# A change to a kernel

A Trainium2 kernel in raw Bass. Each change is traced through the code before it is run; then its result is given, and at the end why.

## The inputs

From the reference program:

~~~python
D_MODEL = 1024
BATCH = 1
SEQ = 1024
DEPTH = 2
HEAD_DIM = 64
Q_HEADS = 8
KV_HEADS = 2
GROUP = Q_HEADS // KV_HEADS
ATTN_WIDTH = Q_HEADS * HEAD_DIM
KV_WIDTH = KV_HEADS * HEAD_DIM
WINDOW = 128
BLOCK = 128
POOL_WIDTH = D_MODEL - ATTN_WIDTH
POOL_WINDOWS = (2, 4, 8, 16)
POOL_GROUPS = len(POOL_WINDOWS)
POOL_GC = POOL_WIDTH // POOL_GROUPS
EVEN_IN = ATTN_WIDTH + 2 * KV_WIDTH + ATTN_WIDTH + POOL_WIDTH + POOL_WIDTH
EVEN_MIX = ATTN_WIDTH + POOL_WIDTH
CONV_WIDTH = D_MODEL
CONV_K = 31
ODD_IN = 3 * CONV_WIDTH
EPS = 1e-6
NEG = -1e30
N_EVEN = (DEPTH + 1) // 2
N_ODD = DEPTH // 2
DEPTH_2 = 1
N_META = 16
D_MIX = D_MODEL
D_ATTN = D_MIX // 2
N_ATTN_HEADS = D_ATTN // HEAD_DIM
D_CONV = D_MIX - D_ATTN
N_CONV_GROUPS = D_CONV // HEAD_DIM
CONV_WIDTH_2 = 3
D_FF = 4 * D_MODEL
Q_BLOCK = 128
EPS_2 = 1e-5
NEG_INF = -1e30
D_IN_PROJ = 3 * D_ATTN + N_ATTN_HEADS + 3 * D_CONV
_drawn_inputs = setup_inputs
def setup_inputs(seed=0):
    out = dict(first_inputs(seed))
    for name, value in second_inputs(seed + 1).items():
        if name != "x":
            out[name + "_2"] = value
    return out
def setup_inputs(seed=0):
    import zlib
    import numpy as np
    out = dict(_drawn_inputs(seed))
    spreads = {}
    factors = {'a_sinks': 3.003,
     'c_ln_b': 3.596,
     'norm_mix_g_2': 3.249,
     'out_norm_g_2': 40.784,
     'norm_mlp_g_2': 12.432,
     'final_norm_g_2': 19.163}
    for name, (base, spread) in spreads.items():
        noise = np.random.default_rng([zlib.crc32(name.encode()), seed]).standard_normal(out[name].shape)
        drawn = base * np.exp(spread * noise) if base else spread * noise
        out[name] = __import__('jax').numpy.asarray(drawn.astype(out[name].dtype))
    for name, factor in factors.items():
        out[name] = (out[name] * factor).astype(out[name].dtype)
    return out
~~~

## The kernel

This version passes the check below. Parts that the changes do not touch are left out, as marked.

~~~python
from contextlib import ExitStack
import concourse.bass as bass
from concourse import mybir
ALU = mybir.AluOpType
ACT = mybir.ActivationFunctionType
AX = mybir.AxisListType
F32 = mybir.dt.float32
F32R = mybir.dt.float32r
BF16 = mybir.dt.bfloat16
I32 = mybir.dt.int32
P = 128
S = 1024
D = 1024
KD = D // P
NB = S // P
HALF = 512
HD = 64
HEADS = 8
GROUP = 4
META = 16
# ... lines 21 to 24 left out
TAPS = 31
# ... lines 26 to 33 left out
C_IN2 = C_OUT1 + KD
C_OUT2 = C_IN2 + 25
C_MLP = C_OUT2 + KD
FG = 4
NG = DF // (FG * P)
C_END = C_MLP + 2 * NG * FG
# ... lines 40 to 47 stand in the diff
ORDER0 = [*range(GB0), *range(GA0, GA0 + 4), *range(GB0, GA0)]
WORDER = [C_IN0 + n for n in ORDER0]
P_OUT0 = (len(WORDER), len(WORDER) + KD)
WORDER += 2 * list(range(C_OUT0, C_IN1))
P_IN1A = len(WORDER)
WORDER += [C_IN1 + 3 * g + n for g in GLU_ORDER for n in (1, 0)]
P_IN1B = len(WORDER)
# ... lines 55 to 63 left out
P_GATEB = len(WORDER)
WORDER += [C_IN1 + 3 * g + 2 for g in range(KD)]
P_IN2A = len(WORDER)
# ... lines 67 to 134 left out
X_IN0, X_OUT0, X_IN1, X_OUT1, X_IN2, X_MLP = 0, (8, 16), (24, 32), (40, 56), (48, 64), 72
G_PRE0, G_POST0, G_PRE1, G_POST1, G_DWB, G_LNG, G_LNB, G_MIX, G_OUTN, G_MLP = range(10)
NGAIN = 10
NW = 3
N_PRE0, N_MLP = range(2)
H_POST0, H_PRE1, H_LN, H_POST1, H_MIX = range(5)
# ... lines 141 to 146 left out
class Signal:
    def __init__(self, sem):
        self.sem = sem
        self.n = 0
    def by(self, ins):
        self.n += 1
        ins.then_inc(self.sem, 1)
        return self.n
def pieces(lo, hi):
    while lo < hi:
        end = min(hi, (lo // HALF + 1) * HALF)
        yield lo, end
        lo = end
def build(nc, x, meta, weights, gains, taps, pool_w, pool_scale, conv_w, b_f, sinks, final_g, out):
    with ExitStack() as ctx:
# ... lines 162 to 172 left out
        X = fixed("X", [P, KD, S])
        o_xh = top[0]
        o_xl = o_xh + KD * L * 4
        XHM = fixed("XHM", [P, KD, L], F32R)
        XLM = fixed("XLM", [P, KD, L], F32R)
# ... lines 178 to 192 left out
        GAINS = fixed("GAINS", [P, NGAIN, KD])
# ... lines 194 to 219 left out
        G1 = at("G1", [P, KD, TAPS - 1 + S], area)
# ... lines 221 to 224 left out
        TAPW = at("TAPW", [P, KD, TAPS], area + 74688)
# ... lines 226 to 260 left out
        XSH = at("XSH", [P, 4, HALF], o_xh, F32R)
        XSL = at("XSL", [P, 4, HALF], o_xh + 8192, F32R)
        XKH = at("XKH", [P, 4, S], o_xh + 16384, F32R)
# ... lines 264 to 273 left out
        STAGE = at("STAGE", [P, 4, HALF], area + 24576)
# ... lines 275 to 305 left out
        OSQ = at("OSQ", [P, D], o_xh + 45056)
        PS = ctx.enter_context(nc.psum_tensor("PS", [P, 8 * HALF], F32))
# ... lines 308 to 315 left out
        def bank(b, n=1):
            return PS[:, b * HALF:(b + n) * HALF]
# ... lines 318 to 330 left out
        x_split = sem("x_split")
# ... lines 332 to 338 left out
        step = Signal(sem("vector_step"))
# ... lines 340 to 363 left out
        h_new = [sem("x_new_a"), sem("x_new_b")]
        h_scaled = [sem("x_scaled_a"), sem("x_scaled_b")]
        cf_ready = [sem("cf_ready_a"), sem("cf_ready_b")]
# ... lines 367 to 375 left out
        group_ready = sem("group_ready")
# ... lines 377 to 489 left out
        BANKS = ({1: 2, 2: 2, 5: 4, 3: 4, 6: 5, 7: 6, 4: 6}, {1: 3, 2: 3, 5: 1, 3: 1, 6: 7, 7: 0, 4: 0})
# ... lines 491 to 502 left out
        def acc(j, q):
# ... lines 504 to 539 left out
        def taps_of(h):
            return [*range(1, TAPS), 0] if h == 0 else list(range(TAPS))
# ... lines 542 to 545 left out
        def wait_freed(eng, job):
            n = JOB[job]
            eng.wait_ge(bank_free[n % 4], n // 4 + 1)
# ... lines 549 to 566 left out
        def _(sp):
# ... lines 568 to 584 left out
            def extended(c):
# ... lines 586 to 591 left out
                for e in range(2):
                    own, first = slice(HD * e, HD * (e + 1)), HD * (1 - e)
# ... lines 594 to 608 left out
            def max_rows(h):
                e = h % 2
                first = HD * (1 - e) + 2
# ... lines 612 to 683 left out
            sp.wait_ge(t_sum, SUMS.index((3, 3)) + 1)
# ... lines 685 to 696 left out
            def load_op(gr, r):
                if gr >= 1:
                    sp.wait_ge(a_hi, highs_done(TILES.index((gr - 1, r)), 0))
# ... lines 700 to 765 left out
        def _(pool):
            made = Signal(consts)
            def const(ins):
                pool.wait_ge(made.sem, made.by(ins))
# ... lines 770 to 808 left out
            def init(ins):
                pool.wait_ge(inited.sem, inited.by(ins))
            def ones_and_zeros(t, e):
                first = HD * (1 - e)
                t = t[first:first + HD, :]
# ... lines 814 to 816 left out
            def init_extended(r):
                for e in range(2):
                    first = HD * (1 - e)
                    init(g.memset(KE[r][e][:, L:LP].bitcast(F32), 0.0))
                    init(g.memset(KE[r][e][first:first + HD, :].bitcast(F32), 1.0))
# ... lines 822 to 824 left out
                if e == 1:
                    init(ones_and_zeros(QM[e], e))
            def initialized(n):
                g.memset(SMALL[:, 95:96], 0.0).then_inc(ext_init, 1)
                pool.wait_ge(ext_init, 1 + n)
# ... lines 830 to 837 stand in the diff
                (c, h), part = TAP_GROUPS[b // 6], b % 6
                for i in range(TAP_BATCH[part], TAP_BATCH[part + 1]):
                    j = taps_of(h)[i]
                    g.tensor_scalar(diagonal(b, i - TAP_BATCH[part]), IDENT[:], TAPW[:, c, j:j + 1], None, ALU.mult)\
                        .then_inc(diag_ready, 1)
            def add_tap(n):
                h, i = n // (TAPS - 1), n % (TAPS - 1) + 1
                pool.wait_ge(tap_product, TAPS * h + i + 1)
                if i >= 2:
# ... lines 847 to 854 stand in the diff
            def high_c1(n):
                made(n - 2, 2)
                g.dma_start(WH[:, C1[n % 2], :], weights[FF1[2 * n]]).then_inc(w_hi[C1[n % 2]], 16)
            def low_c1(n):
                u = C1[n % 2]
# ... lines 860 to 870 left out
            def sums(n):
# ... lines 872 to 874 left out
                if n == 1:
                    pool.wait_ge(x_kept, 16 * (4 + 2 * KD))
                    pool.wait_ge(t_sum, SUMS.index((3, 3)) + 1)
                g.tensor_tensor(t[:, 0, :], c2[:, 0:HALF], c2[:, HALF:], ALU.add).then_inc(ff_sum, 1)
# ... lines 879 to 952 left out
            def sums_v(i):
# ... lines 954 to 961 left out
                g.tensor_tensor(t[:, 0], raw[:, 1, :, 0, :], raw[:, 1, :, 1, :], ALU.add).then_inc(ff_sum, 1)
# ... lines 963 to 994 left out
            for j in range(FG - 1):
                pool.wait_ge(evacuated, accumulated(NC - FG + j, 2))
                g.tensor_tensor(acc(j, 2), acc(j, 2), acc(j, 1), ALU.add).then_inc(ff_sum, 1)
                pool.wait_ge(evacuated, accumulated(NC - FG + j, 3))
                pool.wait_ge(ff_took, TAKES + 5 * j + 4)
                g.tensor_tensor(acc(j, 3), acc(j, 3), acc(j, 6), ALU.add).then_inc(ff_sum, 1)
        @block.tensor
        def _(pe):
# ... lines 1003 to 1018 left out
            def chunk(p, x_ready, meta=False, hooks=None):
# ... lines 1020 to 1022 left out
                first = p < P_OUT0[0]
                pe.wait_ge(evacuated, max(use - 2, USE0) if first else use - 1)
                for k in range(KD):
                    for hook in (hooks or {}).get(k, ()):
                        hook()
                    pe.wait_ge(x_split, x_ready + k + 1)
# ... lines 1029 to 1037 left out
            def half_job(p, job, x_ready=None, hooks=()):
# ... lines 1039 to 1043 left out
                for k in range(KD):
# ... lines 1045 to 1047 left out
                    if x_ready is not None:
                        pe.wait_ge(x_split, x_ready + k + 1)
# ... lines 1050 to 1052 left out
            def front_job(p, job, before, x_ready=None, hooks=()):
# ... lines 1054 to 1059 left out
                for k in range(KD):
# ... lines 1061 to 1063 left out
                    if x_ready is not None:
                        pe.wait_ge(x_split, x_ready + k + 1)
# ... lines 1066 to 1108 left out
            def block0():
# ... lines 1110 to 1141 left out
                def beside(t, part):
                    n = 2 + 2 * t + part
                    if n < 4 * KD:
                        gate_steps(n // KD, (n % KD,))
                    else:
                        pool_mix(n - 4 * KD)
# ... lines 1148 to 1159 left out
                def keys_down(t):
# ... lines 1161 to 1163 left out
                    first = 1 if t < 2 else 0
# ... lines 1165 to 1169 left out
                def values(t):
                    n, half = divmod(t, 2)
                    first = 1 if n == 0 else 0
# ... lines 1173 to 1175 left out
                    for j in range(GROUP):
                        for h in range(first, 2):
                            m = nc.tensor.matmul(bank(6)[:, j * HD:(j + 1) * HD], PT0[:, 2 * j + h, :],
                                                 VT0[:, n - 1 + h, half * HD:(half + 1) * HD],
                                                 start=h == first, stop=h == 1)
# ... lines 1181 to 1191 left out
                for t in range(UNITS0):
                    if t + 1 < UNITS0:
                        scores(t + 1)
                    beside(t, 0)
                    keys_down(t)
                    beside(t, 1)
                    values(t)
                    if t >= 1:
                        turn(t - 1)
                turn(UNITS0 - 1)
# ... lines 1202 to 1209 stand in the diff
                        pe.wait_ge(group_ready, TAP_GROUPS.index((c, h)) + 1)
                    else:
                        pe.wait_ge(cf_ready[h], CONV_GROUPS[h].index(c) + 1)
                    m = nc.tensor.matmul(bank(5), ONES[:], G1[:, c, conv_out(h)], start=i == 0, stop=i == KD - 1,
                                         skip_group_check=True)
                if end == KD:
                    m.then_inc(mu_sum, 1)
            def run_taps(b):
                n, part = divmod(b, 6)
                c, h = TAP_GROUPS[n]
                if part == 0:
                    pe.wait_ge(x_split, (X_IN1[1], X_IN2[0])[h] + KD)
                    wait_freed(pe, (N_A, c, h))
                    if n >= 1:
                        pe.wait_ge(group_ready, n)
                pe.wait_ge(diag_ready, TAPS * n + TAP_BATCH[part + 1])
                for i in range(TAP_BATCH[part], TAP_BATCH[part + 1]):
                    j = taps_of(h)[i]
                    m = nc.tensor.matmul(bank(6), diagonal(b, i - TAP_BATCH[part]),
                                         G1[:, c, h * HALF + j:(h + 1) * HALF + j], start=i == 0, stop=i == TAPS - 1,
                                         skip_group_check=True)
                m.then_inc(taps_run, 1)
# ... lines 1232 to 1248 left out
            def in1():
                for i in range(2 * KD):
                    hooks = {0: ((4, lambda: half_sum(1, H_POST0)),),
                             4: ((5, lambda: half_sum(1, H_PRE1)),)}.get(i, ())
                    half_job(P_IN1A + i, ((N_B, N_A)[i % 2], GLU_ORDER[i // 2], 0), X_IN1[0] if i == 0 else None, hooks)
                    if i == 0:
# ... lines 1255 to 1266 stand in the diff
                for i in range(6):
                    hooks = {3: ((4, lambda: half_sum(0, H_LN)),), 4: ((2, lambda: half_wide(0, H_LN)),)}.get(i, ())
                    half_job(P_IN1C + i, ((N_A, N_B)[LAST_GLU[i][1]], LAST_GLU[i][0], 1), None, hooks)
            def out1_in2():
                for k in range(KD):
                    half_job(P_OUT1A + k, (OUT1, k, 0), X_OUT1[0] if k == 0 else None)
                for k in range(KD):
# ... lines 1274 to 1283 stand in the diff
                              X_IN2[0] if c == 0 else None, hooks)
                    if c == 4:
                        mean1(1, 0, KD)
                for k in range(KD):
                    half_job(P_OUT1B + k, (OUT1, k, 1), X_OUT1[1] if k == 0 else None)
                for c in range(4):
                    hooks = {0: ((6, lambda: half_sum(1, H_POST1)),), 3: ((KD + 1, lambda: half_sum(1, H_MIX)),)}.get(c, ())
                    key_job(P_KA + c, (IN2, 17 + c, 0), (IN2, 16 + c if c else 6, 0), hooks)
                    if c == 0:
                        half_wide(1, H_POST1)
                half_wide(1, H_MIX)
                for i, c in enumerate((*range(8), *range(17, 21))):
                    half_job(P_IN2B + i, (IN2, c, 1), X_IN2[1] if i == 0 else None)
# ... lines 1297 to 1337 left out
            def scores(n):
                h, half, tiles, width, first, last = unit2(n)
# ... lines 1340 to 1359 left out
            def values(n):
                h, half, tiles, width, first, last = unit2(n)
# ... lines 1362 to 1431 left out
            def product(n, q):
# ... lines 1433 to 1441 left out
                elif q == 2:
                    if n < 2:
                        pe.wait_ge(evacuated, USE_MLP)
                    else:
                        pe.wait_ge(ff_copied, COPIES.index((n, 1)) + 1)
# ... lines 1447 to 1588 left out
        def _(act):
            for t, src in ((GAINS, gains), (PSCALE, pool_scale), (CONVW, conv_w), (BF, b_f),
                           (SINKS, sinks), (PW, pool_w)):
                act.dma_start(t[:], src).then_inc(small_in, 16)
# ... lines 1593 to 1595 left out
            def hi(k, src, gain):
                nc.scalar.activation(XH[:, k, :], src, ACT.Copy, scale=GAINS[:, gain, k:k + 1]).then_inc(x_hi, 1)
            def half_hi(h, k, src):
                nc.scalar.activation(XH[:, k, tokens(h)], src, ACT.Copy).then_inc(x_hi, 1)
            def half_square(h, e, k, src):
# ... lines 1601 to 1605 left out
                nc.scalar.activation(dst, src, ACT.Square).then_inc(h_squared[h], 1)
# ... lines 1607 to 1610 left out
            def square(n, k, src, sq=SQ):
# ... lines 1612 to 1615 left out
                nc.scalar.activation(sq[:, k % 2, :], src, ACT.Square).then_inc(squared, 1)
# ... lines 1617 to 1640 left out
            for t in range(UNITS0):
# ... lines 1642 to 1644 left out
                if t < 2:
                    for j in range(GROUP):
                        ins = nc.scalar.copy(PT0[:, 2 * j + 1, :], bank(4, 2)[:, (2 * j + 1) * P:(2 * j + 2) * P])
                else:
                    ins = nc.scalar.copy(PT0[:].rearrange("p a b -> p (a b)"), bank(4, 2))
                ins.then_inc(pt0_copied, 1)
# ... lines 1651 to 1656 left out
            for h in range(2):
                for k in range(KD):
                    if h == 0 and k == 0:
                        act.wait_ge(ya_ready, UNITS0)
                    if h == 1 and k == 0:
                        act.dma_start(TAPW[:], taps).then_inc(taps_in, 16)
# ... lines 1663 to 1671 left out
            def new_squares(h, e, ks):
                for k in ks:
                    act.wait_ge(h_new[h], KD * (e == H_MIX) + k + 1)
# ... lines 1675 to 1680 left out
            def tap_products(p):
                while made[0] < 2 * TAPS:
# ... lines 1683 to 1686 left out
                    tap, col = TAPW[:, ADD_GROUP, j:j + 1], G1[:, ADD_GROUP, h * HALF + j:(h + 1) * HALF + j]
                    if i == 0:
                        wait_freed(act, (N_A, ADD_GROUP, h))
                        act.wait_ge(h_sum[1], H_PRE1 + 1)
                        if h == 1:
                            act.wait_ge(tap_added, TAPS - 1)
                        nc.scalar.activation(SSUMH[1], col, ACT.Identity, scale=tap,
                                             bias=GAINS[:, G_DWB, ADD_GROUP:ADD_GROUP + 1]).then_inc(tap_product, 1)
                    else:
                        if i >= 3:
                            act.wait_ge(tap_added, (TAPS - 1) * h + i - 2)
                        nc.scalar.activation(SQH[:, 1, i % 2, :], col, ACT.Copy, scale=tap).then_inc(tap_product, 1)
# ... lines 1699 to 1704 left out
            act.wait_ge(x_split, X_OUT0[1] + KD)
            for k in range(KD):
                half_out(0, OUT0, H_POST0, k)
                if k == 1:
                    act.wait_ge(meta_in, 16)
                    act.wait_ge(astep.sem, astep.by(nc.scalar.activation(XMT, XMT, ACT.Square,
# ... lines 1711 to 1715 left out
                if k == 6:
                    act.wait_ge(turned, 2)
                    for n in range(KD):
                        ins = nc.scalar.activation(XHM[:, n, 0:META], bank(7)[:, n * META:(n + 1) * META], ACT.Copy,
                                                   scale=GAINS[:, G_MIX, n:n + 1])
                    ins.then_inc(m_hi, 1)
# ... lines 1722 to 1749 left out
            def group_out(n):
                c, h = TAP_GROUPS[n]
                act.wait_ge(taps_run, 6 * (n + 1))
                nc.scalar.activation(G1[:, c, conv_out(h)], bank(6), ACT.Identity,
                                     bias=GAINS[:, G_DWB, c:c + 1]).then_inc(group_ready, 1)
# ... lines 1755 to 1758 left out
            def mid_squares(h, ks):
                for k in ks:
                    act.wait_ge(cf_mid[h], k + 1)
                    half_square(h, H_LN, k, G1[:, k, conv_out(h)])
            def gated_hi(h, between=()):
                for k in range(KD + 1):
# ... lines 1765 to 1767 left out
                    if k < KD:
                        act.wait_ge(cn_ready[h], k + 1)
                        if k >= 2:
                            act.wait_ge(x_split, X_OUT1[h] + k - 1)
                        nc.scalar.activation(bank(GATED_BANKS[h][k % 2]), G1[:, k, conv_out(h)], ACT.Silu,
                                             bias=GAINS[:, G_LNB, k:k + 1]).then_inc(cn_silu[h], 1)
                    if k == 1:
                        act.wait_ge(y1_ready[h], 1)
                        half_hi(h, 0, bank(GATED_BANKS[h][0]))
                    for at_k, run in between:
                        if at_k == k:
                            run()
# ... lines 1780 to 1787 stand in the diff
                tap_products(P_GATEA + g)
            mid_squares(0, range(4))
            sigmoid_b(1, 5)
            tap_products(P_IN1C)
            mid_squares(0, range(4, KD))
            sigmoid_b(1, 6)
# ... lines 1794 to 1797 left out
            def gate_b(g):
                silu_gate(1, g)
                tap_products(P_GATEB + g)
            for k in range(KD):
                half_out(0, OUT1, H_POST1, k)
                tap_products(P_OUT1A + k)
            half_root(0, H_POST1)
# ... lines 1805 to 1808 left out
            new_squares(0, H_MIX, range(4, KD))
            gate_b(3)
            half_root(0, H_MIX)
            gate_b(4)
            scaled_hi(0, H_MIX, range(4))
            gate_b(5)
# ... lines 1815 to 1821 stand in the diff
                nc.scalar.copy(dst[:, 0:LA], ring(job)[:, 0:LA])
                freed_by(nc.scalar.copy(dst[:, LA:LA + LB], beyond(c)), job)
            def back_copy(c, dst):
                job = (IN2, c, 1)
# ... lines 1826 to 1832 stand in the diff
                    assert made[0] == 2 * TAPS
                    mid_squares(1, range(KD))
            half_root(1, H_LN)
            gated_hi(1)
            for k in range(KD):
                half_out(1, OUT1, H_POST1, k)
            half_root(1, H_POST1)
# ... lines 1840 to 1855 left out
            def value_taken(n):
# ... lines 1857 to 1860 left out
                if g < 2:
                    out = VX[:, 4 * g:4 * g + 4, c, :].rearrange("p a (b d) -> p a b d", b=3)[:, :, 0:3:2, :]
                    src = bank(6 + n % 2).rearrange("p (a b d) -> p a b d", a=4, b=2)
                else:
                    out = VX[0:META, NB, c, :].rearrange("p (b d) -> p b d", b=3)[:, 0:3:2, :]
                    src = bank(6 + n % 2)[0:META, 0:P].rearrange("p (b d) -> p b d", b=2)
                nc.scalar.activation(out, src, ACT.Copy).then_inc(v2_taken, 1)
            for c in range(4):
# ... lines 1869 to 1874 left out
                if c == 1:
                    act.wait_ge(evacuated, USE[C_IN2 + I_F] + 1)
                    z, e = T2[0][0:8, :], T2[1][0:8, :]
                    for f, s, b in ((ACT.Abs, 1.0, 0.0), (ACT.Exp, -1.0, 0.0), (ACT.Ln, 1.0, 1.0)):
                        ins = nc.scalar.activation(e, z if f == ACT.Abs else e, f, scale=s, bias=b)
                        if f == ACT.Ln:
                            ins.then_inc(f_log, 1)
                        else:
                            act.wait_ge(astep.sem, astep.by(ins))
# ... lines 1884 to 1904 left out
            def weights_of(n):
                h, half, tiles, width, first, last = unit2(n)
# ... lines 1907 to 1964 left out
            def gained_hi(k):
                act.wait_ge(t_sum, SUMS.index((1, k)) + 1)
                nc.scalar.activation(TH[1][:, k, :], TS[1][:, k, :], ACT.Copy).then_inc(x_hi, 1)
            for i, k in enumerate(OUT2):
                act.wait_ge(evacuated, USE[C_OUT2 + i] + 1)
                act.dma_start(HKEPT[:, k, :], X[:, k, :]).then_inc(x_kept, 16)
                dst, src = (XSH[:, k, :], X[:, k, 0:HALF]) if k < 4 else (XKH[:, k - 4, :], X[:, k, :])
                nc.scalar.activation(dst, src, ACT.Copy, scale=GAINS[:, G_MLP, k:k + 1]).then_inc(x_hi, 1)
# ... lines 1973 to 1975 left out
                if k < 4:
                    act.wait_ge(x_split, x_low(0, k))
                    act.wait_ge(x_kept, 16 * (4 + KD + i + 1))
                    act.wait_ge(squared, KD * N_MLP + i + 1)
                    nc.scalar.activation(X[:, k, :], X[:, k, :], ACT.Copy,
                                         scale=GAINS[:, G_MLP, k:k + 1]).then_inc(x_gained, 1)
                    gained_hi(k)
            act.wait_ge(psum_full, USE_MLP)
            def sums_hi(i):
                for part in range(2):
                    act.wait_ge(t_sum, SUMS.index((i, 2 * part + 1)) + 1)
                    two = slice(2 * part, 2 * part + 2)
                    nc.scalar.activation(TH[i][:, two, :], TS[i][:, two, :], ACT.Copy).then_inc(x_hi, 1)
            def weights_hi(n):
                if n == 1:
                    act.wait_ge(x_split, x_low(0, KD - 1))
# ... lines 1992 to 2006 left out
            def square_kept(n, t):
# ... lines 2008 to 2010 left out
                if t != R12:
                    act.wait_ge(squared, KD * (N_MLP + 1) + SQUARED.index((n, t)) + 1)
# ... lines 2013 to 2070 left out
            for b in range(NB):
# ... lines 2072 to 2075 left out
                ins = nc.scalar.activation(OSQ[:], out_slot(b), ACT.Square, accum_out=r)
                act.wait_ge(astep.sem, astep.by(ins))
# ... lines 2078 to 2081 left out
        def _(dve):
            def then(ins):
                dve.wait_ge(step.sem, step.by(ins))
            def lo(x_ready, k, src, gain):
                dve.wait_ge(x_hi, x_ready + k + 1)
                v.scalar_tensor_tensor(out=XL[:, k, :], in0=src, scalar=GAINS[:, gain, k:k + 1], in1=XH[:, k, :].bitcast(F32),
                                       op0=ALU.mult, op1=ALU.subtract).then_inc(x_split, 1)
            def half_lo(h, x_ready, k, src):
                dve.wait_ge(x_hi, x_ready[h] + k + 1)
                v.tensor_tensor(XL[:, k, tokens(h)], src, XH[:, k, tokens(h)].bitcast(F32),
                                ALU.subtract).then_inc(x_split, 1)
            def half_add(h, e, k):
                dve.wait_ge(h_squared[h], KD * e + k + 1)
                if k >= 2:
                    dve.wait_ge(h_added[h], (KD - 1) * e + k - 1)
                so_far = bank(SQ_BANK[h, e])
                v.tensor_tensor(so_far if k < KD - 1 else SSUMH[h], so_far, SQH[:, h, k % 2, :],
                                ALU.add).then_inc(h_added[h], 1)
# ... lines 2100 to 2102 left out
            def add_square(n, k, sq=SQ, ssum=SSUM):
# ... lines 2104 to 2108 left out
                v.tensor_tensor(ssum[:], sq[:, 0, :] if k == 1 else ssum[:], sq[:, k % 2, :],
                                ALU.add).then_inc(sq_added, 1)
# ... lines 2111 to 2130 left out
            for c in range(U0 + 4):
                dve.wait_ge(psum_full, USE0 + c + 1)
                v.tensor_tensor(P0[:, c, :], slot0(c), RB[:], ALU.mult).then_inc(evacuated, 1)
# ... lines 2134 to 2136 left out
            def windows(g):
# ... lines 2138 to 2147 left out
                v.scalar_tensor_tensor(out=P0[:, U0 + g, w:], in0=PAD[a][:, 16 + w:], scalar=1.0 / w,
                                       in1=P0[:, U0 + g, w:], op0=ALU.mult, op1=ALU.subtract).then_inc(pooled, 1)
# ... lines 2150 to 2152 left out
            for c in range(4):
                windows(c)
                dve.wait_ge(psum_full, USE0 + 10 + c + 1)
                v.tensor_tensor(P0[:, GA0 + c, :], slot0(10 + c), RB[:], ALU.mult).then_inc(evacuated, 1)
# ... lines 2157 to 2160 left out
            def take_gate(g):
                use = USE0 + 14 + g
                dve.wait_ge(psum_full, use + 1)
                v.tensor_tensor(P0[:, GB0 + g, :], slot(1), RB[:], ALU.mult).then_inc(evacuated, 1)
            def mixed(g):
# ... lines 2166 to 2168 left out
                v.scalar_tensor_tensor(out=gb, in0=mix_bank(g), scalar=PSCALE[:, g:g + 1], in1=gb,
                                       op0=ALU.mult, op1=ALU.mult).then_inc(pool_taken, 1)
            def maxima0(t):
# ... lines 2172 to 2179 left out
                for j in range(GROUP):
                    ins = v.tensor_tensor_reduce(SS0[:, t % 2, j, k0:], slot(0)[:, j * 2 * P + k0:(j + 1) * 2 * P],
# ... lines 2182 to 2189 left out
            def output0(t):
# ... lines 2191 to 2201 left out
                for j in range(GROUP):
                    ins = v.tensor_scalar(YT0[:, t % 2, j * HD:(j + 1) * HD], bank(6)[:, j * HD:(j + 1) * HD],
                                          SMALL[:, 56 + j:57 + j], None, ALU.mult)
                ins.then_inc(yt0_ready, 1)
            def gate0(t):
# ... lines 2207 to 2211 left out
                v.tensor_tensor(ga, bank(7)[:, 0:2 * P].rearrange("p (a b) -> p a b", a=2), ga,
                                ALU.mult).then_inc(ya_ready, 1)
# ... lines 2214 to 2225 left out
            for h in range(2):
                for k in range(KD):
                    if h == 0 and k in (1, 3):
                        mixed(2 + k // 2)
                    if h == 0 and k >= 4:
                        dve.wait_ge(pool_taken, k - 3)
# ... lines 2232 to 2238 stand in the diff
                    if k == 0:
                        dve.wait_ge(h_wide[h], e + 1)
                    wait_freed(dve, (stage, k, h))
                    y, x_ = YG[:, k, tokens(h)], X[:, k, tokens(h)]
# ... lines 2243 to 2250 stand in the diff
            def scaled_lo(h, e, x_ready, gain, ks):
                n = KD * (e == H_MIX)
                for k in ks:
                    if k == 0:
                        dve.wait_ge(h_wide[h], e + 1)
                        dve.wait_ge(h_new[h], n + KD)
                    if k < KD:
                        if k >= 2:
                            dve.wait_ge(x_split, x_ready[h] + k - 1)
                        v.scalar_tensor_tensor(out=bank(SCALED_BANKS[h, e][k % 2]), in0=X[:, k, tokens(h)],
                                               scalar=GAINS[:, gain, k:k + 1], in1=bank(4 + h), op0=ALU.mult,
                                               op1=ALU.mult).then_inc(h_scaled[h], 1)
                    if k >= 1:
                        half_lo(h, x_ready, k - 1, bank(SCALED_BANKS[h, e][(k - 1) % 2]))
            def glu(h, i):
                g = GLU_ORDER[i]
                wait_full(dve, (N_A, g, h))
# ... lines 2268 to 2288 stand in the diff
                    if k == 6 and between is not None:
                        between()
                    y = G1[:, k, conv_out(h)]
                    v.scalar_tensor_tensor(out=y, in0=bank(5), scalar=-1.0 / D, in1=y, op0=ALU.mult,
                                           op1=ALU.add).then_inc(cf_mid[h], 1)
                    if k >= 2:
                        half_add(h, H_LN, k - 1)
                half_add(h, H_LN, KD - 1)
            def normed(h, between=None):
                dve.wait_ge(h_wide[h], H_LN + 1)
                dve.wait_ge(cf_mid[h], KD)
                for k in range(KD + 2):
                    if k < KD:
                        y = G1[:, k, conv_out(h)]
                        v.scalar_tensor_tensor(out=y, in0=y, scalar=GAINS[:, G_LNG, k:k + 1], in1=bank(4 + h),
                                               op0=ALU.mult, op1=ALU.mult).then_inc(cn_ready[h], 1)
                    if 1 <= k <= KD:
# ... lines 2306 to 2308 left out
                        v.tensor_tensor(y, y, YG[:, k - 1, tokens(h)], ALU.mult).then_inc(y1_ready[h], 1)
# ... lines 2310 to 2314 left out
            for k in range(1, KD):
                half_add(0, H_POST0, k)
                if k == 4:
# ... lines 2318 to 2321 left out
                    v.tensor_scalar(XMT, XMT, r, None, ALU.mult).then_inc(m_scaled, 1)
                if k == 6:
                    dve.wait_ge(m_hi, 1)
                    for n in range(KD):
                        ins = v.scalar_tensor_tensor(out=XLM[:, n, 0:META], in0=bank(7)[:, n * META:(n + 1) * META],
                                                     scalar=GAINS[:, G_MIX, n:n + 1], in1=XHM[:, n, 0:META].bitcast(F32),
                                                     op0=ALU.mult, op1=ALU.subtract)
                    ins.then_inc(m_split, 1)
            half_inverse(0, H_POST0)
            add_output(0, OUT0, H_POST0, G_POST0, range(4))
            half_add(1, H_POST0, 1)
            add_output(0, OUT0, H_POST0, G_POST0, range(4, KD))
            half_add(0, H_PRE1, 6)
            half_add(0, H_PRE1, 7)
            half_add(1, H_POST0, 2)
            half_inverse(0, H_PRE1)
            half_add(1, H_POST0, 3)
            half_add(1, H_POST0, 4)
            scaled_lo(0, H_PRE1, X_IN1, G_PRE1, range(5))
            half_add(1, H_POST0, 5)
            scaled_lo(0, H_PRE1, X_IN1, G_PRE1, range(5, KD + 1))
            half_add(1, H_POST0, 6)
            half_add(1, H_POST0, 7)
            half_inverse(1, H_POST0)
            dve.wait_ge(taps_in, 16)
            add_output(1, OUT0, H_POST0, G_POST0, range(4))
            glu(0, 0)
            add_output(1, OUT0, H_POST0, G_POST0, range(4, KD))
            half_add(1, H_PRE1, 6)
            half_add(1, H_PRE1, 7)
            glu(0, 1)
            half_inverse(1, H_PRE1)
# ... lines 2354 to 2413 stand in the diff
            normed(1, lambda: front_product(3))
            for k in range(1, KD):
                half_add(1, H_POST1, k)
            half_inverse(1, H_POST1)
            add_output(1, OUT1, H_POST1, G_POST1, range(KD))
            half_add(1, H_MIX, 6)
            half_add(1, H_MIX, 7)
            half_inverse(1, H_MIX)
            wait_freed(dve, (IN2, 20, 0))
            scaled_lo(1, H_MIX, X_IN2, G_MIX, range(KD + 1))
            def take_long(c, dst, add=None):
# ... lines 2425 to 2427 left out
                if add is None:
                    then(v.tensor_copy(dst[:, 0:MA], a))
                    v.tensor_copy(dst[:, MA:], b).then_inc(evacuated, 1)
                else:
                    then(v.tensor_scalar(dst[:, 0:MA], a, add, None, ALU.add))
                    v.tensor_scalar(dst[:, MA:], b, add, None, ALU.add).then_inc(evacuated, 1)
# ... lines 2434 to 2439 left out
            for c in range(4):
# ... lines 2441 to 2449 left out
                v.tensor_tensor(CU[:, c, META:], slot(use), t, ALU.mult).then_inc(evacuated, 1)
# ... lines 2451 to 2453 left out
            def heads_conv(c):
                dve.wait_ge(hn_root, c + 1)
                then(v.reciprocal(Q2[:, c, :], Q2[:, c, :]))
                v.scalar_tensor_tensor(out=CU[:, c, META:], in0=CU[:, c, META:], scalar=GAINS[:, G_OUTN, 4 + c:5 + c],
                                       in1=Q2[:, c, :], op0=ALU.mult, op1=ALU.mult).then_inc(yc_ready, 1)
# ... lines 2459 to 2485 left out
            def max_part(h, i):
# ... lines 2487 to 2493 left out
                if i == NB - 1:
                    dve.wait_ge(m2_part, NB * (h + 1))
                    then(v.tensor_tensor(SMALL[:, 27:28], SMALL[:, 27:28], SMALL[:, 28:29], ALU.max))
                    v.tensor_scalar(SMALL[:, 32:40], SMALL[:, 20:28], -1.0, None, ALU.mult).then_inc(m2_neg, 1)
# ... lines 2498 to 2538 left out
            def scaled(c):
                dve.wait_ge(hn_inv, 4 * (c + 1))
                dve.wait_ge(o2_taken, 4 * (c + 1))
                v.scalar_tensor_tensor(out=Q2[:, c, :], in0=Q2[:, c, :], scalar=GAINS[:, G_OUTN, c:c + 1],
                                       in1=K2[:, c, 0:S], op0=ALU.mult, op1=ALU.mult).then_inc(y2_ready, 1)
# ... lines 2544 to 2589 left out
            def gained_lo(k):
                dve.wait_ge(x_hi, x_high(1, k))
                v.tensor_tensor(TL[1][:, k, :], TS[1][:, k, :], TH[1][:, k, :].bitcast(F32),
                                ALU.subtract).then_inc(x_split, 1)
            def operand_lo(k):
                dve.wait_ge(x_hi, x_high(0, k))
                dst, src, high = ((XSL[:, k, :], X[:, k, 0:HALF], XSH[:, k, :]) if k < 4 else
                                  (XKL[:, k - 4, :], X[:, k, :], XKH[:, k - 4, :]))
                v.scalar_tensor_tensor(out=dst, in0=src, scalar=GAINS[:, G_MLP, k:k + 1], in1=high.bitcast(F32),
                                       op0=ALU.mult, op1=ALU.subtract).then_inc(x_split, 1)
            def third(k):
                v.scalar_tensor_tensor(out=TS[3][:, k, :], in0=X[:, k + 4, HALF:], scalar=GAINS[:, G_MLP, k + 4:k + 5],
                                       in1=X[:, k, HALF:], op0=ALU.mult, op1=ALU.subtract).then_inc(t_sum, 1)
            def second(k):
                dve.wait_ge(t_sum, SUMS.index((3, k)) + 1)
                v.tensor_tensor(TS[2][:, k, :], TS[3][:, k, :], X[:, k, 0:HALF], ALU.add).then_inc(t_sum, 1)
# ... lines 2606 to 2653 left out
            def take_product(n, t):
# ... lines 2655 to 2660 left out
                if t == U2:
                    made(6)
                    dve.wait_ge(ff_copied, COPIES.index((n, 1)) + 1)
                    ins = v.tensor_tensor(SUM2[:], SUM2[:], from_bank(6), ALU.add)
                elif t == U3:
# ... lines 2666 to 2669 left out
                    ins = v.tensor_tensor(SUM3[:], SUM2[:], from_bank(7), ALU.add)
                elif t == C22:
                    made(5)
                    took(U3)
                    ins = v.tensor_tensor(from_bank(6), SUM3[:], from_bank(5), ALU.add)
                elif t == C11:
                    dve.wait_ge(ff_copied, COPIES.index((n, 2)) + 1)
                    ins = v.tensor_tensor(from_bank(2), STAGE[:, n, :], bank(BANKS[n][1]), ALU.add)
                elif t == C21:
                    made(4)
                    ins = v.tensor_tensor(from_bank(4), SUM2[:], from_bank(4), ALU.add)
                elif t == C12:
                    made(3)
                    ins = v.tensor_tensor(from_bank(3), SUM2[:], from_bank(3), ALU.add)
                else:
# ... lines 2685 to 2695 left out
                    ins = v.scalar_tensor_tensor(out=rows_of(n, q), in0=from_bank({R11: 2, R22: 6, R21: 4, R12: 3}[t]),
# ... lines 2697 to 2719 left out
            def accumulate(c, n):
# ... lines 2721 to 2723 left out
                src = bank(BANK2[qs[0]], len(qs))
# ... lines 2725 to 2858 left out
~~~

## The check

Each version is built for the chip and then run in the instruction-level simulator with its race detector on. The run must end, and the outputs must be finite and agree with the reference within bounds. A version can fail by a data race, a semaphore race, a deadlock, NaN or inf, wrong values, a read of memory that it has not written, or a refusal by the build. The simulator fills memory that was never written with NaN and refuses most reads of bytes that still belong to an earlier tile.

## Change 1, to the kernel above

~~~diff
--- before.py
+++ after.py
@@ -40,8 +40,8 @@
 Q0, K0, V0, U0, GB0, GA0 = 0, 4, 5, 6, 10, 14
 OUT0, IN1, OUT1, IN2 = "out0", "in1", "out1", "in2"
 N_A, N_B, N_G = "a", "b", "gate"
-CONV_GROUPS = ((0, 1, 2, 3, 6, 7), (0, 1, 2, 3, 6, 7))
-TAP_GROUPS = ((4, 0), (4, 1))
+CONV_GROUPS = ((4, 0, 1, 2, 3, 6, 7), (0, 2, 1, 3, 7, 6))
+TAP_GROUPS = ((4, 1),)
 ADD_GROUP = 5
 GLU_ORDER = (4, 5, 0, 1, 2, 3, 6, 7)
 TAP_BATCH = (0, 6, 11, 16, 21, 26, TAPS)
@@ -830,8 +830,6 @@
             def diagonals(b):
                 if b == 0:
                     pool.wait_ge(taps_in, 16)
-                    pool.wait_ge(h_new[0], KD)
-                if b == 6:
                     pool.wait_ge(h_new[0], 2 * KD)
                 if b >= 2:
                     pool.wait_ge(taps_run, b - 1)
@@ -847,8 +845,7 @@
                     pool.wait_ge(tap_added, n)
                 dst = SSUMH[1] if i < TAPS - 1 else G1[:, ADD_GROUP, conv_out(h)]
                 g.tensor_tensor(dst, SSUMH[1], SQH[:, 1, i % 2, :], ALU.add).then_inc(tap_added, 1)
-            BUILT = {P_IN1A + 4: (0,), P_IN1A + 6: (1,), P_IN1A + 11: (2,), P_IN1A + 13: (3,), P_IN1A + 15: (4,),
-                     P_IN1B + 1: (5,), P_GATEB + 6: (6, 7), P_IN2A + 2: range(8, 12)}
+            BUILT = {P_GATEB + 6: (0, 1), P_IN2A + 2: range(2, 6)}
             def made(n, q):
                 if n >= 0:
                     pool.wait_ge(ff_made, MADE[n, q])
@@ -1202,8 +1199,10 @@
                 pool_mix(2)
                 pool_mix(3)
             def mean1(h, first, end):
+                if h == 1:
+                    pe.wait_ge(cf_ready[1], CONV_GROUPS[1].index(7) + 1)
                 for i in range(first, end):
-                    c = ((0, 1, 2, 3, 4, 5, 6, 7), (0, 1, 2, 3, 4, 5, 6, 7))[h][i]
+                    c = i
                     if c == ADD_GROUP:
                         pe.wait_ge(tap_added, (TAPS - 1) * (h + 1))
                     elif (c, h) in TAP_GROUPS:
@@ -1255,12 +1254,8 @@
                         half_wide(1, H_POST0)
                     if i == 4:
                         half_wide(1, H_PRE1)
-                    if i >= 8 and i % 2 == 0:
-                        run_taps((i - 8) // 2)
                 for i in range(10):
                     half_job(P_IN1B + i, ((N_B, N_A)[i % 2], GLU_ORDER[i // 2], 1), X_IN1[1] if i == 0 else None)
-                    if i in (0, 2):
-                        run_taps(4 + i // 2)
                 for k in range(KD):
                     half_job(P_GATEA + k, (N_G, k, 0))
                 mean1(0, 0, KD)
@@ -1274,10 +1269,10 @@
                     hooks = {0: ((6, lambda: half_sum(0, H_POST1)),), 1: ((2, lambda: half_wide(0, H_POST1)),),
                              4: ((1, lambda: half_sum(0, H_MIX)),), 5: ((1, lambda: half_wide(0, H_MIX)),)}.get(k, ())
                     half_job(P_GATEB + k, (N_G, k, 1), None, hooks)
-                for b in range(6, 12):
+                for b in range(6):
                     run_taps(b)
                 pe.wait_ge(m_split, 1)
-                pe.wait_ge(group_ready, 2)
+                pe.wait_ge(group_ready, 1)
                 for c in range(8):
                     hooks = ((1, lambda: half_sum(1, H_LN)), (5, lambda: half_wide(1, H_LN))) if c == 7 else ()
                     front_job(P_IN2A + c, (IN2, c, 0), (IN2, c - 2, 0) if c >= 2 else None,
@@ -1780,8 +1775,6 @@
             for i in range(5):
                 sigmoid_b(1, i)
                 tap_products(P_IN1B + 2 * i)
-                if i == 2:
-                    group_out(0)
             act.wait_ge(x_split, X_IN1[1] + KD)
             for g in range(KD):
                 silu_gate(0, g)
@@ -1815,7 +1808,7 @@
             scaled_hi(0, H_MIX, range(4, KD))
             gate_b(6)
             gate_b(7)
-            group_out(1)
+            group_out(0)
             def front_copy(c, dst):
                 job = (IN2, c, 0)
                 wait_full(act, job)
@@ -1826,7 +1819,7 @@
                 wait_full(act, job)
                 freed_by(nc.scalar.copy(dst[:, LA + LB:L], ring(job)), job)
             for c in range(4):
-                act.wait_ge(cf_ready[1], c + 1)
+                act.wait_ge(cf_ready[1], CONV_GROUPS[1].index(c) + 1)
                 front_copy(2 * c, CU[:, c, :])
                 tap_products(P_IN2A + 2 * c)
                 if c == 2:
@@ -2232,7 +2225,7 @@
                     half_lo(h, X_OUT0, k, P0[:, GA0 + k if k < 4 else GB0 + k - 4, tokens(h)])
             then(v.memset(G1[:, :, 0:TAPS - 1], 0.0))
             then(v.memset(ONES[:], 1.0))
-            def add_output(h, stage, e, gain, ks):
+            def add_output(h, stage, e, gain, ks, beside=None):
                 if stage == OUT0:
                     dve.wait_ge(x_back, 16 * KD)
                 for k in ks:
@@ -2243,8 +2236,11 @@
                     scaled = bank(ADD_BANK[h, e]) if (h, e) in ADD_BANK else y
                     if k >= 1:
                         dve.wait_ge(h_new[h], KD * (e == H_POST1) + k)
-                    then(v.scalar_tensor_tensor(out=scaled, in0=y, scalar=GAINS[:, gain, k:k + 1], in1=bank(4 + h),
-                                                op0=ALU.mult, op1=ALU.mult))
+                    n = step.by(v.scalar_tensor_tensor(out=scaled, in0=y, scalar=GAINS[:, gain, k:k + 1],
+                                                       in1=bank(4 + h), op0=ALU.mult, op1=ALU.mult))
+                    if beside is not None:
+                        beside(k)
+                    dve.wait_ge(step.sem, n)
                     v.tensor_tensor(x_, x_, scaled, ALU.add).then_inc(h_new[h], 1)
                     if k >= 3:
                         half_add(h, e + 1, k - 2)
@@ -2268,21 +2264,57 @@
                 wait_freed(dve, (N_B, g, h))
                 dst = G1[:, g, TAPS - 1 + h * HALF:TAPS - 1 + (h + 1) * HALF]
                 freed_by(v.tensor_tensor(dst, ring((N_A, g, h)), dst, ALU.mult), (N_A, g, h))
-            def conv(h, g, first=0, end=TAPS):
-                acc = bank(7)
+            summed, closed = {}, {}
+            def tap(h, g, i, b):
+                j = taps_of(h)[i]
+                acc, src, weight = bank(b), G1[:, g, h * HALF + j:(h + 1) * HALF + j], TAPW[:, g, j:j + 1]
+                if i == 0:
+                    wait_freed(dve, (N_A, g, h))
+                    dve.wait_ge(x_split, X_IN1[1] + KD)
+                    if b in closed:
+                        dve.wait_ge(*closed[b])
+                    summed[b] = step.by(v.tensor_scalar(acc, src, weight, GAINS[:, G_DWB, g:g + 1], ALU.mult, ALU.add))
+                elif i < TAPS - 1:
+                    dve.wait_ge(step.sem, summed[b])
+                    summed[b] = step.by(v.scalar_tensor_tensor(out=acc, in0=src, scalar=weight, in1=acc, op0=ALU.mult,
+                                                               op1=ALU.add))
+                else:
+                    dve.wait_ge(step.sem, summed[b])
+                    v.scalar_tensor_tensor(out=src, in0=src, scalar=weight, in1=acc, op0=ALU.mult,
+                                           op1=ALU.add).then_inc(cf_ready[h], 1)
+                    closed[b] = (cf_ready[h], CONV_GROUPS[h].index(g) + 1)
+            def conv(h, g, first, end):
                 for i in range(first, end):
-                    j = taps_of(h)[i]
-                    src, tap = G1[:, g, h * HALF + j:(h + 1) * HALF + j], TAPW[:, g, j:j + 1]
+                    tap(h, g, i, 7)
+            def pair(h, g, g2, b2, glus):
+                for i in range(TAPS):
+                    if i in glus:
+                        glu(*glus[i])
+                    tap(h, g, i, 7)
+                    tap(h, g2, i, b2)
+            def split(h, g, b2):
+                sums = (7, b2)
+                for i in range(TAPS - 1):
+                    j, b = taps_of(h)[i], sums[i % 2]
+                    acc, src, weight = bank(b), G1[:, g, h * HALF + j:(h + 1) * HALF + j], TAPW[:, g, j:j + 1]
                     if i == 0:
                         wait_freed(dve, (N_A, g, h))
-                        dve.wait_ge(x_split, X_IN1[1] + KD)
-                        then(v.tensor_scalar(acc, src, tap, GAINS[:, G_DWB, g:g + 1], ALU.mult, ALU.add))
-                    elif i < TAPS - 1:
-                        then(v.scalar_tensor_tensor(out=acc, in0=src, scalar=tap, in1=acc, op0=ALU.mult, op1=ALU.add))
+                        dve.wait_ge(*closed[7])
+                        ins = v.tensor_scalar(acc, src, weight, GAINS[:, G_DWB, g:g + 1], ALU.mult, ALU.add)
+                    elif i == 1:
+                        dve.wait_ge(*closed[b2])
+                        ins = v.tensor_scalar(acc, src, weight, None, ALU.mult)
                     else:
-                        v.scalar_tensor_tensor(out=src, in0=src, scalar=tap, in1=acc, op0=ALU.mult,
-                                               op1=ALU.add).then_inc(cf_ready[h], 1)
-                        dve.wait_ge(cf_ready[h], CONV_GROUPS[h].index(g) + 1)
+                        dve.wait_ge(step.sem, summed[b])
+                        ins = v.scalar_tensor_tensor(out=acc, in0=src, scalar=weight, in1=acc, op0=ALU.mult, op1=ALU.add)
+                    summed[b] = step.by(ins)
+                j = taps_of(h)[TAPS - 1]
+                src = G1[:, g, h * HALF + j:(h + 1) * HALF + j]
+                dve.wait_ge(step.sem, summed[b2])
+                then(v.scalar_tensor_tensor(out=src, in0=src, scalar=TAPW[:, g, j:j + 1], in1=bank(7), op0=ALU.mult,
+                                            op1=ALU.add))
+                v.tensor_tensor(src, bank(b2), src, ALU.add).then_inc(cf_ready[h], 1)
+                closed[7] = closed[b2] = (cf_ready[h], CONV_GROUPS[h].index(g) + 1)
             def mids(h, between=None):
                 dve.wait_ge(mu_sum, h + 1)
                 for k in range(KD):
@@ -2354,60 +2386,62 @@
             scaled_lo(1, H_PRE1, X_IN1, G_PRE1, range(4))
             glu(0, 2)
             scaled_lo(1, H_PRE1, X_IN1, G_PRE1, range(4, KD + 1))
-            for i in range(3, KD, 2):
-                g = (i - 3) // 2
-                conv(0, g, 0, 16)
-                glu(0, i)
-                conv(0, g, 16)
-                if i + 1 < KD:
-                    glu(0, i + 1)
-            conv(0, 3, 0, 8)
-            glu(1, 0)
-            conv(0, 3, 8, 20)
-            glu(1, 1)
-            conv(0, 3, 20)
-            glu(1, 2)
-            conv(0, 6, 0, 12)
-            glu(1, 3)
-            conv(0, 6, 12)
-            glu(1, 4)
-            conv(0, 7)
-            conv(1, 0)
-            conv(1, 1, 0, 4)
+            pair(0, 4, 0, 6, {2: (0, 3), 8: (0, 4), 17: (0, 5), 26: (0, 6)})
+            pair(0, 1, 2, 6, {2: (0, 7), 12: (1, 0), 21: (1, 1)})
+            pair(0, 3, 6, 6, {0: (1, 2), 7: (1, 3), 16: (1, 4)})
+            split(0, 7, 6)
+            conv(1, 0, 0, 12)
             mids(0)
-            conv(1, 1, 4, 9)
+            conv(1, 0, 12, 17)
             half_inverse(0, H_LN)
-            conv(1, 1, 9, 12)
+            conv(1, 0, 17, 20)
             glu(1, 5)
             normed(0, lambda: glu(1, 6))
-            conv(1, 1, 12, 20)
-            glu(1, 7)
-            k = 1
-            for g, first, end in ((1, 20, 26), (1, 26, TAPS), (2, 0, 6), (2, 6, 12), (2, 12, 18), (2, 18, 24), (2, 24, TAPS)):
-                conv(1, g, first, end)
-                half_add(0, H_POST1, k)
-                k += 1
+            for i in range(TAPS):
+                if i == 12:
+                    glu(1, 7)
+                if i in (14, 19, 23, 28):
+                    half_add(0, H_POST1, 1 + (14, 19, 23, 28).index(i))
+                if i < 11:
+                    tap(1, 0, 20 + i, 7)
+                else:
+                    tap(1, 1, i - 11, 7)
+                if i == 0:
+                    dve.wait_ge(x_split, X_OUT1[0] + KD)
+                tap(1, 2, i, 6)
+            conv(1, 1, 20, 25)
+            half_add(0, H_POST1, 5)
+            conv(1, 1, 25, TAPS)
+            half_add(0, H_POST1, 6)
             conv(1, 3, 0, 4)
+            half_add(0, H_POST1, 7)
+            conv(1, 3, 4, 8)
             half_inverse(0, H_POST1)
-            add_output(0, OUT1, H_POST1, G_POST1, range(KD))
+            add_output(0, OUT1, H_POST1, G_POST1, range(KD), lambda k: tap(1, 3, 8 + k, 7))
             half_add(0, H_MIX, 6)
             half_add(0, H_MIX, 7)
-            conv(1, 3, 4, 8)
+            conv(1, 3, 16, 20)
             half_inverse(0, H_MIX)
-            conv(1, 3, 8, 12)
+            conv(1, 3, 20, 24)
             scaled_lo(0, H_MIX, X_IN2, G_MIX, range(KD + 1))
-            conv(1, 3, 12)
             def front_product(c):
                 job = (IN2, 2 * c + 1, 0)
                 wait_full(dve, job)
                 wait_freed(dve, (IN2, 2 * c, 0))
                 v.tensor_tensor(CU[:, c, 0:LA], ring(job)[:, 0:LA], CU[:, c, 0:LA], ALU.mult)
                 freed_by(v.tensor_tensor(CU[:, c, LA:LA + LB], beyond(2 * c + 1), CU[:, c, LA:LA + LB], ALU.mult), job)
-            conv(1, 6)
-            front_product(0)
-            conv(1, 7, 0, 14)
+            for i in range(TAPS):
+                if i == 28:
+                    front_product(0)
+                if i < 7:
+                    tap(1, 3, 24 + i, 7)
+                else:
+                    tap(1, 6, i - 7, 7)
+                if i == 0:
+                    dve.wait_ge(x_split, X_IN2[0] + KD)
+                tap(1, 7, i, 5)
+            conv(1, 6, 24, TAPS)
             front_product(1)
-            conv(1, 7, 14)
             mids(1, lambda: front_product(2))
             half_inverse(1, H_LN)
             wait_freed(dve, (IN2, 6, 0))
~~~

### Trace

1. Hunks in order.
   - Tables: `CONV_GROUPS` becomes `((4, 0, 1, 2, 3, 6, 7), (0, 2, 1, 3, 7, 6))`, `TAP_GROUPS` becomes `((4, 1),)`.
   - GpSimd: `diagonals(0)` waits `h_new[0]` at 2*KD; `BUILT` keeps batches 0 to 5.
   - TensorE: `mean1` gains a wait for h == 1. `run_taps` leaves `in1`; `out1_in2` runs batches 0 to 5, then waits `group_ready` 1.
   - ScalarE: the early `group_out(0)` goes, the late one is renumbered, and the `front_copy` wait is indexed through `CONV_GROUPS`.
   - VectorE: `add_output` gains `beside`. `tap`, `pair` and `split` are new, with sums in banks 7, 6 and 5. The schedule is rewritten.

2. Does each `cf_ready` count name the right group? For h = 0, `pair(0, 4, 0, ...)` at i = 30 issues group 4 (count 1), then group 0 (2). `pair(0, 1, 2)` gives 3 and 4, `pair(0, 3, 6)` gives 5 and 6, and `split(0, 7, 6)` gives 7. That is the tuple.
   For h = 1, the mixed loop ends group 0 at i = 10 (20 + 10 = 30), count 1. Group 2 ends at i = 30, count 2. Group 1 has had taps 0 to 19 and ends in `conv(1, 1, 25, TAPS)`, count 3. Group 3 ends at i = 6 of the last loop (24 + 6), count 4; group 7 at i = 30, count 5; `conv(1, 6, 24, TAPS)`, count 6. That is `(0, 2, 1, 3, 7, 6)`. All increments come from VectorE, which the Trainium skill's PSUM page calls strict FIFO.

3. Are all 31 taps of each group run once? Group (1,0): 0-11, 12-16, 17-19, then 20-30. Group (1,1): 0-19 in the mixed loop (i = 11 to 30), 20-24, 25-30. Group (1,3): 0-3, 4-7, 8-15 through `tap(1, 3, 8 + k, 7)` for k = 0 to 7, 16-19, 20-23, 24-30. Group (1,6): 0-23 (i = 7 to 30), then 24-30. Complete.

4. Is each running sum read after it is written? A tap waits `dve.wait_ge(step.sem, summed[b])` before reading `acc`. `step` counts one engine's instructions, so later increments by other helpers only raise it. A new group in an old bank waits `closed[b]`. For example, tap (1,1,0) in bank 7 waits `cf_ready[1]` 1, set by group 0 just before.
   In `split`, i = 28 is the last sum in bank 7 and i = 29 the last in bank 6. The final wait on `summed[b2]` is on the later count, so it covers both. The bias enters once, at i = 0, and bank 6 starts with a plain multiply.
   `then(...)` orders the write of `src` before the `tensor_tensor` that reads it.

5. Are the operands legal? Each tap has `src` in SBUF and `acc` in PSUM. The closing `v.tensor_tensor(src, bank(b2), src, ALU.add)` also has one PSUM tensor. The Trainium skill's PSUM page allows one PSUM tensor input on VectorE and a 4-byte write there. Closed.

6. Does an in-place close destroy a later input? For h = 0 the last j is 0, writing columns 0 to 511; h = 1 reads columns 512 and up. h = 0 reads to column 541 and `glu(1, g)` writes 542 to 1053. For h = 1 the last j is 30, writing 542 to 1053 after that group's other reads. `split` also writes j = 0 last.

7. Is every GLU input there first? `GLU_ORDER` is (4, 5, 0, 1, 2, 3, 6, 7). Pair 4/0 needs GLU 0 and 2, done before. Pair 1/2 needs 3 and 4, issued at i = 2 and 8. Pair 3/6 needs 5 and 6, issued at 17 and 26. Group 7 needs 7, at i = 2 of the second pair. For h = 1, groups 0, 1 and 2 need GLU 2, 3 and 4, all in the third pair; 3 and 6 need 5 and 6, around `normed(0)`; 7 needs 7, at i = 12 of the mixed loop. GLU calls keep their old order, so the job ring drains in the same order.

8. Who else holds bank 6? First use waits `dve.wait_ge(x_split, X_IN1[1] + KD)` at i = 0, the same gate `run_taps` had. The h = 0 use ends before `mids(0)`, and tap (1,0,0) waits `cf_ready[0]` 7. Before tap (1,2,0,6) comes `dve.wait_ge(x_split, X_OUT1[0] + KD)`, which covers the gated values of half 0.
   TensorE's `run_taps(0)` waits X_IN2[0] + KD. Before `scaled_lo(0, H_MIX, ...)`, tap (1,3,0) has waited `closed[7]` = count 3, so group 2 is out of bank 6. `SQ_BANK`, `ADD_BANK` and `GATED_BANKS` are left out; whether one puts bank 6 under the half_adds of that loop is not visible.

9. Who else holds bank 5? `mids(0)` reads it and finishes earlier on VectorE. Tap (1,7,0,5) follows `dve.wait_ge(x_split, X_IN2[0] + KD)`, so scaled values there are consumed, and the high parts too since `half_lo` waits `x_hi`. TensorE next writes bank 5 in `mean1(1, ...)`. Could its matmul for c = 0 start at count 1, over group 7's live sum? The added `CONV_GROUPS[1].index(7) + 1` = 5 is waited first, and count 5 comes from the instruction that last reads bank 5. Closed.

10. Can the front jobs deadlock? TensorE passes `group_ready` 1 after `group_out(0)`, which needs `taps_run` 6. VectorE reaches i = 28 and needs job 1 full and job 0 freed by ScalarE's first `front_copy` (count 1). Job 3 then gets job 1 freed; job 4 needs job 2 freed, where ScalarE waits count 3, already reached.
    `mean1(1)` after job 4 waits count 6. VectorE reaches 6 needing only `front_product(0)`, and `front_product(1)` needs jobs 2 and 3, both issued before job 4. `front_product(2)` inside `mids(1)` needs job 5, issued after the mean. No cycle.

11. Is `front_copy` still late enough? The waits are 1, 3, 2, 4. ScalarE passes 3 before the third, so each wait covers at least the groups that c + 1 covered. Closed.

12. Do the diagonals still match? Batches 0 to 5 all belong to (4,1). `TAPS * n + TAP_BATCH[part + 1]` with n = 0 runs 6, 11, ..., 31. `diagonals(b)` waits `taps_run` b - 1 from b = 2, and GpSimd builds 0, 1 and then 2 to 5 while TensorE runs them. The `h_new[0]` 2*KD wait is met by `add_output(0, OUT1, ...)`, which does not need these diagonals. The removed `group_out(0)` is replaced by group 4 at count 1, which `mean1(0)` awaits through `cf_ready[0]`.

13. Does `beside` break `add_output`? The count `n` is taken before the tap, and `dve.wait_ge(step.sem, n)` still precedes the add that reads `scaled`. Bank 7 already held a live sum across this call, so `scaled` is not meant to lie there.

14. Weighing: no printed line yields a fault. The riskiest new access is the sum of group (1,7) in bank 5, closed by the X_IN2[0] wait before it and the count-5 wait in `mean1`. The remaining doubt is the hidden bank tables for bank 6. The forecast is a pass.

Verdict before the run: it passes the check (chance of passing: 84 in 100).

### Result

The version passed the check. It also gave the right result on a Trainium2 chip.

## Why change 1 passed

A near version failed with a data race:

~~~text
PsumBankConflict: PSUM bank conflict (core 0): PE WRITE(PS) and the earlier DVE READ(PS) both use PSUM bank 5, partitions 0-31, and nothing orders them: the earlier instruction is DVE instruction #999 and engine PE is only synchronized with DVE instructions through #993.
[cut]
~~~

From that version to this one:

~~~diff
--- before.py
+++ after.py
@@ -1200,6 +1200,8 @@
                 pool_mix(3)
             def mean1(h, first, end):
+                if h == 1:
+                    pe.wait_ge(cf_ready[1], CONV_GROUPS[1].index(7) + 1)
                 for i in range(first, end):
-                    c = ((0, 1, 2, 3, 4, 5, 6, 7), (0, 1, 2, 3, 4, 5, 6, 7))[h][i]
+                    c = i
                     if c == ADD_GROUP:
                         pe.wait_ge(tap_added, (TAPS - 1) * (h + 1))
~~~

The tightest place is bank 5. The last convolution loop keeps the sum of group (1,7) there with `tap(1, 7, i, 5)`, and `mean1(1, 0, KD)` accumulates into the same bank. Its first matmul, c = 0, needs only `cf_ready[1]` at 1, a count reached far earlier, when group 0 closed.

What orders the two is `pe.wait_ge(cf_ready[1], CONV_GROUPS[1].index(7) + 1)`. In `(0, 2, 1, 3, 7, 6)` that is count 5, and its increment comes from the last tap of group 7, the last VectorE instruction to read that sum. In the kernel before the change, `conv` summed only in `bank(7)`, so the per-group waits were enough.

The near version lacks this wait. Its message reports a PE write and DVE read #999 in bank 5, with PE synchronized with DVE only through #993. It names no source lines; the pair is likely the first mean matmul and a tap of group 7. The other difference, `c = i`, gives the same order as the old table.

The deciding rule is the Trainium skill's on PSUM: TensorE and VectorE may not touch one bank and quadrant at once, so a semaphore must separate them. The message enforces the same rule.

The trace in hindsight. The forecast was right. Step 9 decided it: it asked whether the c = 0 matmul could start at count 1 over group 7's live sum, and closed that with the wait for count 5, the line the near version lacks. The recount of counts, taps and GLU order in steps 2, 3 and 7 agrees with the code. Step 8 left bank 6 partly open because `SQ_BANK`, `ADD_BANK` and `GATED_BANKS` are left out, and step 13 rested on what the passing code already held in bank 7. The simulator pass finds no conflict on either bank there, and the chip run separately gave the right result.

To carry over. When a second running sum is moved into a PSUM bank that another engine writes later, check that the writer's first instruction waits for the close of that sum, not merely for its own first operand.
